# A change to a kernel

A Trainium2 kernel in Tile. Each change is traced through the code before it is run; then its result is given, and at the end why.

## The inputs

From the reference program:

~~~python
D_MODEL = 1024
BATCH = 1
SEQ = 512
DEPTH = 2
GRID_W = 64
CTX_LEN = 256
SSD_HEADS = 16
SSD_HEAD_DIM = 64
SSD_INNER = SSD_HEADS * SSD_HEAD_DIM
SSD_GROUPS = 2
SSD_STATE = 128
SSD_CONV = 5
SSD_CHUNK = 128
SSD_XBC = SSD_INNER + 2 * SSD_GROUPS * SSD_STATE
HG_HEADS = 8
HG_DK = 128
HG_DV = D_MODEL // HG_HEADS
HG_INNER_K = HG_HEADS * HG_DK
HG_INNER_V = HG_HEADS * HG_DV
HG_CHUNK = 64
IN_SIZES = (SSD_INNER, SSD_XBC, 2 * SSD_HEADS, HG_INNER_K, 2 * HG_INNER_K, HG_INNER_V, HG_INNER_V)
IN_TOTAL = sum(IN_SIZES)
MIX_OUT = SSD_INNER + HG_INNER_V
CONF_KERNEL = 31
D_FF = 2816
FFN_CONV = 3
N_EVEN = (DEPTH + 1) // 2
N_ODD = DEPTH // 2
ALPHA = (2 * DEPTH) ** 0.25
BETA = (8 * DEPTH) ** -0.25
EPS = 1e-5
F32 = jnp.float32
_first_inputs = first_inputs
_narrow_inputs = first_inputs
DEPTH_2 = 1
HEAD_DIM = 64
NSA_HEADS = 6
NSA_KV_HEADS = 2
NSA_GROUP = NSA_HEADS // NSA_KV_HEADS
RWKV_HEADS = 4
MOBA_HEADS = 6
D_NSA = NSA_HEADS * HEAD_DIM
CMP_LEN = 32
BIG = 1e9
def setup_inputs(seed=0):
    out = dict(first_inputs(seed))
    for name, value in second_inputs(seed + 1).items():
        if name != "x":
            out[name + "_2"] = value
    return out
def setup_inputs(seed=0):
    import zlib
    import numpy as np
    out = dict(_drawn_inputs(seed))
    spreads = {}
    factors = {'ssd_d': 8.0, 'nsa_cmp_pos_2': 2.858}
    for name, (base, spread) in spreads.items():
        noise = np.random.default_rng([zlib.crc32(name.encode()), seed]).standard_normal(out[name].shape)
        drawn = base * np.exp(spread * noise) if base else spread * noise
        out[name] = jnp.asarray(drawn.astype(out[name].dtype))
    for name, factor in factors.items():
        out[name] = (out[name] * factor).astype(out[name].dtype)
    return out
~~~

## The kernel

This version passes the check below. Parts that the changes do not touch are left out, as marked.

~~~python
import math
from contextlib import ExitStack, nullcontext
import itertools
import numpy as np
import concourse.bass as bass
import concourse.tile as tile
from concourse import mybir
F32 = mybir.dt.float32
F32R = mybir.dt.float32r
I32 = mybir.dt.int32
AF = mybir.ActivationFunctionType
OP = mybir.AluOpType
AX = mybir.AxisListType
P = 128
T = 512
TC = 256
# ... lines 17 to 35 left out
class Pack:
    def __init__(self):
        self.parts, self.at, self.n = [], {}, 0
    def add(self, name, a):
        self.at[name] = (self.n, a.shape[1])
        self.parts.append(a)
        self.n += a.shape[1]
def lay_out(i):
# ... lines 44 to 73 left out
    for nm, src in (("rmu", "mu"), ("rw0", "w0"), ("ra0", "a0"), ("rkk", "k_k"), ("rka", "k_a"), ("rrk", "r_k"),
                    ("rlw", "lnx_w"), ("rlb", "lnx_b")):
        pk.add(nm, _cols(g("rw_" + src)))
# ... lines 77 to 117 left out
    neg = np.float32(-1e30)
# ... lines 119 to 128 left out
class Norm:
# ... lines 130 to 135 left out
    def weights(self, pool, g, b):
# ... lines 137 to 148 left out
        nc.tensor.matmul(ps, K.cm("ones"), r, start=True, stop=True)
# ... lines 150 to 153 left out
    def tile(self, n, s, piv=(), free=False):
        K, nc = self.K, self.nc
        self.s.append(s)
        if self.mean:
            if n == 0:
                self.sh = sh = self.pool.tile([P, T], F32R, name="sh") if self.pool else K.t("sh", F32R)
                nc.scalar.copy(sh, s)
                pp = K.x("pp")
                nc.tensor.matmul(pp, K.mean128, sh, start=True, stop=True)
                self.piv = K.t("pv")
                nc.scalar.copy(self.piv, pp)
                for t in piv:
                    nc.gpsimd.tensor_sub(t, t, self.piv)
            if not free:
                nc.vector.tensor_sub(s, s, self.piv)
        q = K.t("q")
        nc.scalar.activation(q, s, AF.Square)
        G = nc.gpsimd
        if self.mean:
            self.plain(0, s, n)
        self.plain(3, q, n)
        if self.gb:
            self.weighed(1, s, n, 1)
            self.weighed(2, s, n, 2)
            self.weighed(4, q, n, 1)
# ... lines 179 to 206 left out
    def half(self, n, s, h):
        K, nc = self.K, self.nc
        mm = nc.tensor.matmul
        if h == 0 and len(self.s) < KD:
            self.s.append(s)
# ... lines 212 to 215 left out
        if n == self.n0:
            self.st[h] = K.x("st", (P, 2, 5))
            for i, j in enumerate(sorted(self.sums)):
# ... lines 219 to 231 left out
    def stats(self, h):
# ... lines 233 to 237 left out
        if not self.mean:
            nc.scalar.activation(ms, st[:, :, 3], AF.Sqrt, bias=K.epsc[:, self.eps:self.eps + 1], scale=1.0 / D)
# ... lines 240 to 243 left out
        V.scalar_tensor_tensor(ms, st[:, :, 3], 1.0 / D, ms, op0=OP.mult, op1=OP.subtract)
        nc.scalar.activation(ms, ms, AF.Sqrt, bias=K.epsc[:, self.eps:self.eps + 1])
# ... lines 246 to 248 left out
        if self.gb:
# ... lines 250 to 258 left out
            nc.scalar.activation(rs, v2, AF.Sqrt, bias=self.c[:, 2:3], scale=1.0 / D)
# ... lines 260 to 262 left out
    def spread(self, vs):
        K = self.K
        R = K.x("R", (P, len(vs), 256))
        for i, v in enumerate(vs):
            for c in range(2):
                self.nc.tensor.matmul(R[:, i, c * P:(c + 1) * P], v[:, c:c + 1].to_broadcast([P, P]), K.ident,
                                      start=True, stop=True)
        return [R[:, i] for i in range(len(vs))]
class Kern:
    def __init__(self, tc, ins, out, at, es, dbg=None):
# ... lines 273 to 283 left out
        self.psa = pool("psa", 1, bass.MemoryType.PSUM)
        self.aux = pool("aux", 3, bass.MemoryType.PSUM)
        self.consts()
    def pool(self, name, bufs, space=None, es=None, **kw):
        kw = dict(kw)
        if space is not None:
            kw["space"] = space
        return (es or self.es).enter_context(self.tc.tile_pool(name=name, bufs=bufs, **kw))
# ... lines 292 to 294 left out
    def consts(self):
# ... lines 296 to 299 left out
        self.ident = cst.tile([P, P], F32, name="ident")
        nc.gpsimd.memset(self.ident, 1.0)
        nc.gpsimd.affine_select(self.ident, self.ident, pattern=[[1, P]], base=0, channel_multiplier=-1,
# ... lines 303 to 315 left out
        self.identr = cst.tile([P, P], F32R, name="identr")
        nc.vector.tensor_copy(self.identr, self.ident)
# ... lines 318 to 321 left out
    def cm(self, name):
        j = ("le", "lt", "ge", "gt", "ones", "head", "su", "ui").index(name)
        return self.cmt[j // 4 * 4][:, j % 4]
# ... lines 325 to 348 left out
        mm = self.nc.tensor.matmul
        mm(acc, wl, xh, start=first, stop=False)
        mm(acc, wh, xh, start=False, stop=False)
        mm(acc, wh, xl, start=False, stop=last)
    def dense(self, w, n, kt, xh, xl, group=1, hook=None):
        accs = [self.acc() for _ in range(group)]
        for k0 in range(0, kt, 8):
            k1 = min(kt, k0 + 8)
            ws = []
            for g in range(group):
                ws.append(self.ready.pop() if self.ready else
# ... lines 360 to 376 left out
    def t(self, name, dt=F32):
        return self.tmp.tile([P, T], dt, name=name, tag="t", bufs=8)
# ... lines 379 to 388 left out
    def head_load(self, ws):
        r = []
        for i, w in enumerate(ws):
            self.soon = i in self.SOON_H
            r.append((self.acc(), *self.wload(w.rearrange("p k c -> p (k c)"), KD * P)))
        self.soon = 0
        return r
    def ahead(self, w):
        self.soon = self.SOON
        self.ready.append(self.wload(w.rearrange("p k c -> p (k c)"), KD * P))
# ... lines 399 to 406 left out
    def tail(self, norm, w, kt, xh, xl, resid, fin, nt, nxt=(), hook=None):
        ws, rs = {}, []
        for h, hs in enumerate(self.halves()):
# ... lines 410 to 427 left out
            rs.append(norm.stats(h))
# ... lines 429 to 434 left out
        for h, hs in enumerate(self.halves()):
# ... lines 436 to 439 left out
    def post_ln(self, norm, ab, g, b):
        nc = self.nc
        o = {}
        def fin(h, hs, rs, ns=range(KD)):
# ... lines 444 to 449 left out
            for n in ns:
# ... lines 451 to 454 left out
                nc.scalar.activation(t, s, AF.Identity, bias=B[:, n:n + 1], scale=A[:, n:n + 1])
# ... lines 456 to 460 left out
    def post_ln_rms(self, norm, g, b, gname):
        nc = self.nc
        o = {}
        def fin(h, hs, rs, ns=range(KD)):
# ... lines 465 to 468 left out
            for n in ns:
# ... lines 470 to 472 left out
                nc.scalar.activation(s, s, AF.Identity, bias=b[:, n:n + 1], scale=g[:, n:n + 1])
# ... lines 474 to 514 left out
    def ada_head(self, q):
        nc = self.nc
        pr = self.x("pr")
        for k in range(0, KD, 2):
# ... lines 519 to 521 left out
            for j in range(2):
                r = raw[:, j * 512:(j + 1) * 512]
                nc.tensor.matmul(pr[:2], self.sv[:, k + j], r, start=k + j == 0, stop=k + j == KD - 1)
# ... lines 525 to 529 left out
        row = self.t("adarow")
        nc.vector.tensor_copy(row[:2], pr[:2])
        for j in range(4):
            nc.tensor.transpose(pt[:, j], row[:2, j * P:(j + 1) * P], self.ident[:2, :2])
# ... lines 534 to 559 left out
    def ada_steps(self, gens):
        for q, f in enumerate(gens):
# ... lines 562 to 569 left out
    def fuse_mod(self, name, g, b, scale, shift):
        nc = self.nc
        ab = self.cst.tile([P, 16], F32, name=name)
        nc.vector.tensor_mul(ab[:, 0:8], g, scale)
        nc.vector.tensor_mul(ab[:, 8:16], b, scale)
        nc.vector.tensor_add(ab[:, 8:16], ab[:, 8:16], shift)
        return ab[:, 0:8], ab[:, 8:16]
    def modulated_inputs(self, first):
# ... lines 578 to 583 left out
        def load(half):
            for k in range(4 * half, 4 * half + 4):
# ... lines 586 to 592 left out
                for src, r in zip(("x", "ctx"), land[k]):
                    nc.sync.dma_start(r, self.i[src][:, k])
        def modulate(half):
            for k in range(4 * half, 4 * half + 4):
                for a, h, l in ((0, xh, xl), (1, ch, cl)):
                    r = land[k][a]
                    sc, sh = [self.hm[2 * b + half][:, a, k % 4:k % 4 + 1] for b in (1, 0)]
                    if a == 0:
                        nc.scalar.activation(r, r, AF.Identity, scale=sc, bias=sh)
# ... lines 602 to 642 left out
    def x(self, name="x", shape=(P, T)):
        return self.aux.tile(list(shape), F32, name=name, tag="x")
# ... lines 645 to 649 left out
                return e.value
    def par(self, a, every, b):
        done = used = 0
        for c in b:
            done += c
            while used * every < done and next(a, 0) is None:
                used += 1
    def ssd_dt(self, products):
# ... lines 658 to 667 stand in the diff
        self.wy = sp.tile([P, 4, M], F32, name="wy")
        self.dec = sp.tile([P, 4, M], F32, name="dec")
        a, c = self.drain(products)
        bias = self.col("dt_bias")[:M]
        xp = self.xbcp
        v = xp.tile([P, N], F32, name="dtv", tag="xbc", bufs=4)[:M]
        nc.vector.tensor_scalar(v[:, :T], a[:M], bias, None, op0=OP.add)
        nc.vector.tensor_scalar(v[:, T:], c[:M, :TC], bias, None, op0=OP.add)
        e = xp.tile([P, N], F32, name="dte", tag="xbc", bufs=4)[:M]
        u = xp.tile([P, N], F32, name="dtu", tag="xbc", bufs=4)[:M]
        nc.scalar.activation(e, v, AF.Abs)
        nc.scalar.activation(e, e, AF.Exp, scale=-1.0)
        nc.vector.tensor_scalar(u, e, 1.0, None, op0=OP.add)
        w = xp.tile([P, N], F32, name="dtw", tag="xbc", bufs=4)[:M]
        nc.vector.tensor_scalar(w, u, -1.0, None, op0=OP.add)
        nc.vector.tensor_sub(e, e, w)
        nc.scalar.activation(u, u, AF.Ln)
        nc.vector.tensor_add(u, u, e)
        nc.vector.scalar_tensor_tensor(v, v, 0.0, u, op0=OP.max, op1=OP.add)
        ea = sp.tile([M, 1], F32, name="ea")
        nc.scalar.activation(ea, self.col("a_log")[:M], AF.Exp)
# ... lines 689 to 702 stand in the diff
            for q in range(6):
                nc.tensor.transpose(pt[:, q], src[:, q * P:(q + 1) * P], self.ident[:M, :M])
            nc.vector.tensor_copy(dst, pt)
        pt = self.x("ptp", (P, 4, M))
        for q in range(4):
# ... lines 708 to 718 stand in the diff
        ones = self.cm("ones")
        for q in range(6):
            mm(pw[:, q, F], self.cm("gt"), at[:, q, F], start=True, stop=q != 4)
            if q == 4:
                mm(pw[:, q, F], ones, at[:, 5, F], start=False, stop=True)
            mm(pw[:, q, B], self.cm("lt"), at[:, q, B], start=True, stop=q != 5)
            if q == 5:
                mm(pw[:, q, B], ones, at[:, 4, B], start=False, stop=True)
        for q in range(4):
            mm(pw[:, 6 + q, F], self.cm("le"), at[:, q, F], start=True, stop=True)
            mm(pw[:, 6 + q, B], self.cm("ge"), at[:, q, B], start=True, stop=True)
        pd = self.x("pd", (P, 4, M))
        for q in range(4):
            mm(pd[:, q], ones, at[:, q], start=True, stop=True)
        for s in (F, B):
            nc.scalar.activation(self.ws[:, :, s], pw[:, 0:6, s], AF.Exp)
            nc.scalar.activation(self.wy[:, :, s], pw[:, 6:10, s], AF.Exp)
            nc.scalar.activation(self.dec[:, :, s], pd[:, :, s], AF.Exp)
            nc.vector.tensor_mul(self.ws[:, :, s], self.ws[:, :, s], self.dtt[:, :, s])
    def conv1(self, j, lat, ctx):
        nc = self.nc
        o = self.xbcp.tile([P, T + TC], F32, name="xbc", tag="xbc", bufs=4)
        for ps, o0, n in ((lat, 0, T), (ctx, T, TC)):
# ... lines 742 to 744 left out
            nc.scalar.activation(a, ps[:, :n], AF.Identity, bias=self.col("scb", j), scale=self.col("scw", 2 * 12 + j))
# ... lines 746 to 751 left out
    def ssd_inputs(self, g, sp):
# ... lines 753 to 756 left out
        bt = sp.tile([P, 6, P], F32, name="bt")
        for q0, n in ((0, 4), (4, 2)):
            pt = self.x("ptb")
            for q in range(n):
                nc.tensor.transpose(pt[:, q * P:(q + 1) * P], bT[:, (q0 + q) * P:(q0 + q + 1) * P], self.ident)
            nc.scalar.copy(bt[:, q0:q0 + n].rearrange("p a b -> p (a b)"), pt[:, :n * P])
        ct = sp.tile([P, T], F32, name="ct")
        nc.gpsimd.tensor_copy(ct, cT[:, :T])
        pc = self.x("pcb")
# ... lines 766 to 773 stand in the diff
            for q0, n in ((0, 4), (4, 2)):
                pt = self.x("ptx")
                for q in range(n):
                    nc.tensor.transpose(pt[:, q * P:(q + 1) * P], xT[:, (q0 + q) * P:(q0 + q + 1) * P], self.ident)
                nc.scalar.copy(xs[:, q0:q0 + n, j * P:(j + 1) * P], pt.rearrange("p (q c) -> p q c", c=P)[:, :n])
# ... lines 779 to 785 stand in the diff
        h3 = lambda v: v.rearrange("p (h c) -> p h c", c=64)
        y = self.y[g] = sp.tile([P, 4, 512], F32, name="y", bufs=1)
        for q in range(4):
            nc.gpsimd.tensor_mul(h3(y[:, q]), h3(xs[:, q]),
                                 self.dsk[:, 8 * g:8 * g + 8].unsqueeze(2).to_broadcast([P, 8, 64]))
        Ss = [sp.tile([P, 512], F32, name=f"S{d}", bufs=1) for d in range(2)]
        for d in range(2):
            pS = self.x("pS")
            for a, q in enumerate((4, 5)):
# ... lines 795 to 807 left out
                xw = self.t("xw")
                nc.vector.tensor_mul(h3(xw), h3(xs[:, q]), self.heads(self.ws, q, d, g))
                pS = self.x("pS")
                mm(pS, bt[:, q], xw, start=True, stop=True)
                nc.gpsimd.tensor_mul(h3(S), h3(S), self.heads(self.dec, q, d, g))
                nc.vector.tensor_add(S, S, pS)
        def part(h, w):
            py = self.x("py", (P, 4, 64))
            for q in range(4):
# ... lines 817 to 837 stand in the diff
                    part(*late)
                yield
            w = ws[0]
            nc.vector.tensor_add(w, w, ws[1])
            if not self.PYL:
                part(h, w)
            yield
            late = h, w
        if self.PYL:
            part(*late)
            yield
    def ssd_z(self, g, tile):
# ... lines 850 to 863 left out
        for q in range(4):
            z = tile()
            nc.scalar.activation(z, acc[q], AF.Silu)
            zs.append(z)
    def ssd_out(self, g):
        nc, sp = self.nc, self.ssdp
        y = self.y[g]
        ss = sp.tile([P, 4], F32, name="ss", bufs=2)
# ... lines 872 to 875 left out
        self.rsqrt(sp, ss, ss, 1.0 / 512, LN_EPS)
        for q in range(4):
            nc.vector.tensor_scalar(y[:, q], y[:, q], ss[:, q:q + 1], None, op0=OP.mult)
        for j in range(4):
            pt = self.x("pty")
            for q in range(4):
                nc.tensor.transpose(pt[:, q * P:(q + 1) * P], y[:, q, j * P:(j + 1) * P], self.ident)
            o = self.yc_tile()
            nc.scalar.activation(o, pt, AF.Identity, scale=self.col("ssd_nw", 4 * g + j))
# ... lines 885 to 892 left out
    def alt(self, t, first):
        def at(m, o=0, n=T):
            step = (T if first == 0 else -T) + m
            return bass.AP(tensor=t.tensor, offset=t.offset + first * T + o,
# ... lines 897 to 918 left out
    def hg_in(self, h):
# ... lines 920 to 922 left out
        for d in range(2):
            a, c = yield from self.dense2(i["wf"], 8 * d + h)
            nc.scalar.activation(f[:, d], a, AF.Sigmoid)
            nc.scalar.activation(kk[:, d], a, AF.Sigmoid, scale=-1.0)
            nc.scalar.activation(fc[:, d], c[:, :TC], AF.Sigmoid)
            nc.scalar.activation(kc[:, d], c[:, :TC], AF.Sigmoid, scale=-1.0)
# ... lines 929 to 934 left out
    def hg_head(self, h):
        nc, gp = self.nc, self.glap
        mm = nc.tensor.matmul
# ... lines 938 to 940 left out
        for d in range(2):
            sp = gp.tile([P, TC], F32, name="sp", bufs=1)
            rev = lambda a, o: bass.AP(tensor=a.tensor, offset=a.offset + o, ap=[a.ap[0], [-1, TC - 1]])
            if d == 0:
                nc.vector.memset(sp[:, TC - 1:], 1.0)
                nc.vector.tensor_tensor_scan(rev(sp, TC - 2), rev(fc[:, 0], TC - 1), self.zero.to_broadcast([P, TC - 1]), 1.0,
                                             op0=OP.mult, op1=OP.add)
            else:
                nc.vector.memset(sp[:, 0:1], 1.0)
                nc.vector.tensor_tensor_scan(sp[:, 1:], fc[:, 1, :TC - 1], self.zero.to_broadcast([P, TC - 1]), 1.0, op0=OP.mult,
                                             op1=OP.add)
            nc.gpsimd.tensor_mul(kc[:, d], kc[:, d], sp)
        pt = self.x("ptk")
        kt = gp.tile([P, 4, P], F32, name="kt", bufs=1)
        for d in range(2):
            for a in range(2):
                nc.tensor.transpose(pt[:, (2 * d + a) * P:(2 * d + a + 1) * P], kc[:, d, a * P:(a + 1) * P], self.ident)
# ... lines 958 to 970 left out
        pa = self.x("pa")
        for c in range(4):
            s = slice(c * P, (c + 1) * P)
            mm(pa[:, s], kcur[:, s], q[:, s], start=True, stop=True)
        nc.vector.tensor_mul(A, pa.rearrange("p (c t) -> p c t", t=P),
                             self.ident.unsqueeze(1).to_broadcast([P, 4, P]))
# ... lines 977 to 989 left out
        while m <= 64:
            pa = self.x("pa")
            for c in range(4):
                s = slice(c * P, (c + 1) * P)
                mm(pa[:, s], kcur[:, s], self.alt(qq, 1)(m, c * P, P), start=True, stop=True)
            nc.vector.copy_predicated(A2.rearrange("p (c t) -> p c t", t=P), self.lvl(m), pa.rearrange("p (c t) -> p c t", t=P))
            np_ = T // (2 * m)
            def half(t, o0, o1, e=m):
                return bass.AP(tensor=t.tensor, offset=t.offset + o0, ap=[t.ap[0], [T + o1 - o0, 2], [2 * m, np_], [1, m]])
            def sib(o0, o1):
                st = tv.ap[1][0]
                return bass.AP(tensor=tv.tensor, offset=tv.offset + o0,
# ... lines 1002 to 1016 left out
        for c in range(3):
            nc.tensor.transpose(pt[:, c * P:(c + 1) * P], kk[:, 0, c * P:(c + 1) * P], self.ident)
        k2 = gp.tile([P, 3, P], F32, name="k2f", bufs=1)
        nc.scalar.copy(k2, pt[:, :384].rearrange("p (a b) -> p a b", b=P))
        kt2.append(k2)
        pt = self.x("ptk2")
        for c in range(1, 4):
            nc.tensor.transpose(pt[:, (c - 1) * P:c * P], kk[:, 1, c * P:(c + 1) * P], self.ident)
        k2 = gp.tile([P, 3, P], F32, name="k2b", bufs=1)
        nc.scalar.copy(k2, pt[:, :384].rearrange("p (a b) -> p a b", b=P))
        kt2.append(k2)
        yield
        st = [[None] * 4, [None] * 4]
        for d in range(2):
            cur = s0[:, d]
            order = list(range(4)) if d == 0 else [3, 2, 1, 0]
            for n, c in enumerate(order):
# ... lines 1034 to 1051 left out
        p3 = lambda v: v.rearrange("p (c t) -> p c t", t=P)
        nc.vector.tensor_reduce(rs, p3(sq), axis=AX.X, op=OP.add)
        self.rsqrt(gp, rs, rs, 1.0 / P, LN_EPS)
        o = self.t("o")
        nc.vector.tensor_mul(p3(o), p3(po), rs.unsqueeze(2).to_broadcast([P, 4, P]))
# ... lines 1057 to 1059 left out
        for c in range(4):
            nc.tensor.transpose(pt[:, c * P:(c + 1) * P], o[:, c * P:(c + 1) * P], self.ident)
        y = self.yc_tile()
        nc.vector.scalar_tensor_tensor(y, pt, self.col("hg_nw", h), sg, op0=OP.mult, op1=OP.mult)
        self.put_yc(8 + h, y, nc.gpsimd)
        yield
    def lvl(self, m):
        j = int(math.log2(m))
        return self.lv[:, j].bitcast(I32).unsqueeze(1).to_broadcast([P, 4, P])
    SSD_EVERY = (2.4, 3.0)
    HG_EVERY = 2.2
# ... lines 1071 to 1076 stand in the diff
        right = dict(side="right", reuse_waits="tile")
        left = dict(reuse_waits="tile")
        self.ycd = self.pool("ycd", 1, bass.MemoryType.DRAM).tile([P, 12, T], F32, name="ycd")
        self.ycat = self.pool("ycat", 1, es=es, **right)
        self.yc, self.sin, self.y, self.zs, self.v, self.hin = {}, {}, {}, {}, {}, {}
        self.ctxp = self.pool("ctxp", 1, es=esc, **right)
        ess = ExitStack()
        self.ssdp = self.pool("ssdp", 1, es=ess, **right)
        self.xbcp = self.pool("xbcp", 1, es=esx, **left)
        pa = self.pool("ssda", 1, es=esa, **left)
        pb = self.pool("ssdb", 1, es=ess, **right)
        chain = lambda *g: (c for x in g for c in x)
        dt, s0 = self.dense2(self.i["wdt"], 0, 48), self.ssd_inputs(0, pa)
# ... lines 1090 to 1096 stand in the diff
        self.drain(self.ssd_out(0))
        esa.close()
# ... lines 1099 to 1105 stand in the diff
        self.drain(self.ssd_z(1, lambda: self.t("z")))
        self.drain(self.ssd_out(1))
        ess.close()
        esg.close()
        self.gbufs = 2
        self.glap = self.pool("glapb", 1, es=esg, **left)
        raw = lambda: self.glap.tile([P, T], F32, name="adaraw", bufs=2)
        ada = self.ada_steps([self.ada_rest(0, 4 + q, raw) for q in range(8)])
        def inputs(h):
            if h < 8:
                for n, c in enumerate(chain(self.hg_v(h // 2) if h % 2 == 0 else (), self.hg_in(h))):
# ... lines 1117 to 1135 left out
    def mix_split(self, k):
        nc = self.nc
        op, bufs = (self.outp, 7) if k < 15 else (self.outq, 1)
# ... lines 1139 to 1146 left out
        self.yh.append(a)
        self.yl.append(b)
    def mix_first(self, raw):
# ... lines 1150 to 1155 left out
        for n in range(self.FIRST):
            a = self.acc()
            self.mix_pre.append(a)
# ... lines 1159 to 1171 left out
    def mix_out(self):
# ... lines 1173 to 1181 left out
        for n, a in enumerate(self.mix_pre):
# ... lines 1183 to 1217 left out
    def conformer(self, xh, xl, x, pre):
# ... lines 1219 to 1230 left out
        for a in range(UB):
# ... lines 1232 to 1234 left out
            us.append(up)
# ... lines 1236 to 1242 left out
        def diag(n, j):
            dgs[n, j] = o = []
            for v in (w(j, n), wlo[:, j * 8 + n:j * 8 + n + 1]):
                d = cp.tile([P, P], F32R, name="dg", bufs=self.DG_BUFS)
                nc.scalar.activation(d, self.ident, AF.Identity, scale=v)
                o.append(d)
        def tap(pc, n, j, s, f):
            uh, ul = uhl[n]
            d = dgs[n, j]
            nc.tensor.matmul(pc, d[0], ul[:, s], start=f, stop=False)
            nc.tensor.matmul(pc, d[0], uh[:, s], start=False, stop=False)
            nc.tensor.matmul(pc, d[1], uh[:, s], start=False, stop=False)
        seq = [c for n in range(KD) for c in (8 + n, n)]
        ws = dict(zip(seq[3:], self.ready))
# ... lines 1257 to 1271 left out
        def glu(n, pg, pa):
            g = self.t("gate")
            nc.scalar.activation(g, pg, AF.Sigmoid, bias=self.col("cb1", 8 + n))
            up = us[n % UB]
            nc.vector.scalar_tensor_tensor(up[:, c15:c15 + T], pa, self.col("cb1", n), g, op0=OP.add, op1=OP.mult)
# ... lines 1277 to 1280 left out
            built.append(n)
        def inputs():
            accs = {}
            late = []
            for i, c in enumerate(seq):
                if i < 3:
                    accs[c] = pre.pop(0)
# ... lines 1288 to 1303 left out
                if i % 2:
# ... lines 1305 to 1307 left out
                    else:
                        late.append(f)
# ... lines 1310 to 1312 left out
        def bank(n):
            pc = self.x("pc")
            for j in range(self.TAPS_PE[n]):
                tap(pc, n, j, slice(j, j + T), j == 0)
                more(1)
                next(st, 0)
            if self.TAPS_PE[n] or n > 1:
                nc.tensor.matmul(pc, less, norm.sh, start=not self.TAPS_PE[n], stop=True)
            banks[n] = pc
        def conv(n):
# ... lines 1323 to 1328 left out
            pc = banks[n]
            pl, ts = None, []
            def scaled(k):
                if k < np_:
                    t = cp.tile([P, T], F32, name="ptap", bufs=4)
                    nc.scalar.activation(t, at(31 - np_ + k), AF.Copy, scale=w(31 - np_ + k, n))
                    ts.append(t)
            scaled(0)
            m = nv - 3
            for j in range(nv):
# ... lines 1339 to 1342 left out
                if j == 0 and n < 2:
                    nc.vector.tensor_scalar(pc, at(j), w(j, n), None, op0=OP.mult)
                else:
                    nc.vector.scalar_tensor_tensor(pc, at(j0 + j), w(j0 + j, n), pc, op0=OP.mult, op1=OP.add)
# ... lines 1347 to 1353 left out
            nc.vector.scalar_tensor_tensor(cvs[n], pc, self.col("cdb", n), pl, op0=OP.add, op1=OP.add)
# ... lines 1355 to 1366 left out
        def more(n):
            for _ in range(n):
                if order:
                    diag(*order.pop(0))
# ... lines 1371 to 1374 left out
        with self.tc.manual_schedule():
            for i, _ in enumerate(inputs()):
# ... lines 1377 to 1390 left out
            for n in whole:
                pc = self.acc()
                for j in range(31):
                    tap(pc, n, j, slice(j, j + T), j == 0)
                    more(1)
                    next(st, 0)
                nc.tensor.matmul(pc, less, norm.sh, start=False, stop=True)
                nc.scalar.activation(cvs[n], pc, AF.Identity, bias=self.col("cdb", n))
# ... lines 1399 to 1404 left out
        for h in range(2):
            pc = self.acc()[:, :T // 2]
            for j in range(31):
                tap(pc, n, j, slice(hs[h].start + j, hs[h].start + j + 256), j == 0)
            nc.tensor.matmul(pc, less, norm.sh[:, hs[h]], start=False, stop=True)
            nc.scalar.activation(cvs[n][:, hs[h]], pc, AF.Identity, bias=self.col("cdb", n))
            norm.half(n, cvs[n], h)
            rs.append(norm.stats(h))
# ... lines 1413 to 1415 left out
        for h, hs in enumerate(self.halves()):
            R, MR = rs[h]
            for n in range(KD):
# ... lines 1419 to 1421 left out
                nc.scalar.activation(s, s, AF.Silu, bias=self.col("clb", n), scale=self.col("clg", n))
# ... lines 1423 to 1435 left out
        for n in range(KD - nt):
            pd = pre.pop(0) if pre else self.dense(w2, n, KD, hh, hl)[0]
# ... lines 1438 to 1443 left out
    def rsqrt(self, pool, o, v, scale, eps):
# ... lines 1445 to 1448 left out
        V.tensor_scalar(x, v, scale, eps, op0=OP.mult, op1=OP.add)
# ... lines 1450 to 1472 left out
    def rwmix(self, o, j):
        nc = self.nc
        ps = self.pre.pop(0) if self.pre else self.dense(self.i["wrw"], j, KD, self.xh, self.xl)[0]
        nc.scalar.activation(o, ps, AF.Identity, scale=self.omu[:, j:j + 1])
        nc.vector.scalar_tensor_tensor(o[:, 1:], ps[:, :T - 1], self.col("rmu", j), o[:, 1:], op0=OP.mult, op1=OP.add)
    def rwkv_prep(self, hp):
        nc, rp = self.nc, self.rwp
        mm = nc.tensor.matmul
# ... lines 1481 to 1495 left out
        nc.scalar.activation(lw, p1, AF.Sigmoid, bias=self.col("rw0", hp))
        a = self.t("a")
        nc.scalar.activation(a, p2, AF.Sigmoid, bias=self.col("ra0", hp))
        for c in range(8):
            s = slice(c * 64, c * 64 + 64)
            V.tensor_tensor_scan(cu[:, s], self.ones.to_broadcast([P, 64]), lw[:, s], 0.0, op0=OP.mult, op1=OP.add)
        G.tensor_sub(lw, cu, lw)
        sq = self.t("sq")
        nc.scalar.activation(sq, k, AF.Square, scale=self.col("rkk", hp))
        pn = self.x("pn")
        mm(pn, self.cm("head"), sq, start=True, stop=True)
# ... lines 1507 to 1516 left out
        mm(pb, self.cm("head"), u, start=True, stop=True)
        ex = self.t("ex")
        nc.scalar.activation(ex, cu, AF.Exp, scale=-W2)
        nc.scalar.activation(bt, cu, AF.Exp, scale=W2)
        nc.scalar.activation(ar[:, 0], lw, AF.Exp, scale=-W2)
# ... lines 1522 to 1528 left out
        for n, (nm, src) in enumerate((("v", v), ("al", ar[:, 0]), ("b", bt), ("kt", k))):
            pt = self.x("ptr")
            for b in range(4):
                nc.tensor.transpose(pt[:, b * P:(b + 1) * P], src[:, b * P:(b + 1) * P], self.ident)
            o = rp.tile([P, 4, P], F32, name=f"tok{nm}{hp}")
            nc.scalar.copy(o, pt.rearrange("p (a b) -> p a b", b=P))
            tok[nm] = o
        V.tensor_mul(v, pb, v)
        return ar, bt, k, v, tok
    def rwkv_inv(self, pr, b):
        nc = self.nc
        mm = nc.tensor.matmul
# ... lines 1541 to 1543 left out
        bc = lambda m: m.unsqueeze(1).to_broadcast([P, 4, P])
        mat = lambda n: self.resp.tile([P, 4, P], F32, name=n, tag="res", bufs=10)
        lv = lambda j: bc(self.lv[:, j].bitcast(I32))
        su, ui = self.cm("su"), self.cm("ui")
        s = slice(b * P, (b + 1) * P)
        NT, MT, PT, QT = [mat(n) for n in ("NT", "MT", "PT", "QT")]
        for i, (p, h) in enumerate(hd):
            ar, bt, kt = pr[p][:3]
# ... lines 1552 to 1558 left out
        nc.scalar.copy(Tm, bc(self.ident))
        for j in range(6):
            Y = self.rwny[:, j % 2]
            py = self.x("pyy", (P, 4, P))
            for i in range(4):
                if j == 0:
                    nc.tensor.transpose(py[:, i], NT[:, i], self.ident)
# ... lines 1566 to 1572 left out
            for i in range(4):
                nc.tensor.transpose(pt[:, i], Tm[:, i], self.ident)
# ... lines 1575 to 1582 left out
    def rwkv_state(self, pr, b):
        nc, rp = self.nc, self.rwp
        mm = nc.tensor.matmul
# ... lines 1586 to 1588 left out
        tk = lambda nm, p, b, h, tp=slice(0, P): pr[p][4][nm][tp, b, hs[h]]
# ... lines 1590 to 1599 left out
        for i, (p, h) in enumerate(hd):
            mm(pm[:, i], MT[:, i], pr[p][4]["v"][:, b], start=True, stop=True)
# ... lines 1602 to 1605 left out
        for i, (p, h) in enumerate(hd):
# ... lines 1607 to 1610 left out
        for i, (p, h) in enumerate(hd):
# ... lines 1612 to 1617 left out
        for c in range(2):
# ... lines 1619 to 1621 left out
            for z in range(2):
                for p in range(2):
                    l = t1[:, p] if z == 0 else pr[p][0][:, 1, b * P:(b + 1) * P]
# ... lines 1625 to 1627 left out
            if b < 3 or c < 1:
                pS = self.x("pSr", (P, 2, P))
                for p in range(2):
                    tok = pr[p][4]
# ... lines 1632 to 1636 left out
                for h, e in zip(hs, (V, nc.gpsimd)):
                    e.tensor_mul(new[h, :, h], sw[h], self.wc[h, :, 2 * b + c:2 * b + c + 1].to_broadcast([64, 2, 64]))
# ... lines 1639 to 1641 left out
        for i, (p, h) in enumerate(hd):
            mm(po[:, i], QT[:, i], pr[p][4]["v"][:, b], start=True, stop=False)
# ... lines 1644 to 1647 left out
    def rwkv_blocks(self, pr):
        self.rwny = self.wp.tile([P, 2, 4, P], F32, name="rwny", tag="wl", bufs=3)
        yield from self.rwkv_inv(pr, 0)
        for b in range(4):
            st = self.rwkv_state(pr, b)
            next(st)
            nx = self.rwkv_inv(pr, b + 1) if b < 3 else iter(())
            for n, _ in enumerate(nx):
# ... lines 1656 to 1660 left out
            if b % 2:
                while self.y2 is None:
                    yield
                yield from self.rwkv_out(pr, b // 2)
                self.rw_half = b // 2
    def rwkv_out(self, pr, half):
        nc, rp = self.nc, self.rwp
        mm = nc.tensor.matmul
# ... lines 1669 to 1674 left out
        bc = lambda v: v.rearrange("p (q a) -> p q a", q=2).unsqueeze(3).to_broadcast([P, 2, 4, 64])
# ... lines 1676 to 1685 left out
        for hp in range(2):
            bv = pr[hp][3][:, hs]
            o = self.oall[:, hp, hs]
            pt = self.x("pto")
            for b in range(2):
                nc.tensor.transpose(pt[:, b * P:(b + 1) * P], o[:, b * P:(b + 1) * P], self.ident)
# ... lines 1692 to 1698 left out
    def att_ft(self, j, nm):
# ... lines 1700 to 1706 left out
        if nm[:2] in ("mk", "ks", "kw"):
            o = []
            for j in range(2):
# ... lines 1710 to 1713 left out
                o.append(t)
        else:
            o = (self.ring("mq") if nm[0] == "m" else self.t(nm + "T") if nm in ("kc", "vc") else
                 self.attp.tile([P, T], F32, name="ft" + nm))
            nc.scalar.copy(o, ps)
        self.ft[nm] = o
# ... lines 1720 to 1760 left out
    def compress_in(self, is_v, src):
# ... lines 1762 to 1764 left out
        for g in range(2):
# ... lines 1766 to 1768 left out
            for a in range(2):
                zi = bass.AP(tensor=z.tensor, offset=z.offset + 16 * a, ap=[z.ap[0], [2, 8], [16, 31]])
                nc.vector.tensor_add(zp[a][:, :, g], zi, pos[:, 8 * a:8 * a + 8].unsqueeze(2).to_broadcast([P, 8, 31]))
        return zp
    def compress(self, zp):
        nc, ap = self.nc, self.attp
        mm = nc.tensor.matmul
# ... lines 1776 to 1789 left out
        for j in range(4):
            nc.tensor.transpose(pt[:, 62 * j:62 * j + 62], hid[:, j * P:(j + 1) * P], self.ident[:62, :62])
# ... lines 1792 to 1812 left out
    def att_unit(self, tb, qk, one, v, gate, out, add=False):
# ... lines 1814 to 1820 left out
        for j, (q, h, k) in enumerate(qk):
# ... lines 1822 to 1826 left out
            nc.tensor.matmul(p[:, tb * P:], self.identr, self.mneg, start=False, stop=True, skip_group_check=True)
            ps.append(p)
# ... lines 1829 to 1836 left out
        for j in range(2):
# ... lines 1838 to 1840 left out
            nc.scalar.activation(e, ps[j], AF.Exp, bias=mx[:, j:j + 1], scale=0.125, accum_out=sm[:, j:j + 1])
            es.append(e)
# ... lines 1843 to 1847 left out
        for j0 in range(0, 2, m):
            p = self.acc()
            for j in range(j0, j0 + m):
                for b in range(tb + 1):
                    s = slice((j - j0) * w + b * P, (j - j0) * w + (b + 1) * P)
                    nc.tensor.transpose(p[:, s], es[j][:, b * P:(b + 1) * P], self.ident)
                    tt.append((j0 // m, s))
# ... lines 1855 to 1861 left out
        for i, (t, s) in enumerate(tt):
            j, b = divmod(i, tb + 1)
# ... lines 1864 to 1874 left out
    def att_cmp(self, tb, out, add):
# ... lines 1876 to 1878 left out
        for g in range(2):
# ... lines 1880 to 1886 left out
            nc.tensor.matmul(s3, self.identr, self.mcmp[:, tb:tb + 1].to_broadcast([P, 3, 32]), start=True, stop=False,
# ... lines 1888 to 1893 left out
            nc.vector.tensor_sub(e3, s3, mx.unsqueeze(2).to_broadcast([P, 3, 32]))
            nc.scalar.activation(e[:, :96], e[:, :96], AF.Exp, scale=0.125)
# ... lines 1896 to 1899 left out
            nc.vector.tensor_mul(e3, e3, sm.unsqueeze(2).to_broadcast([P, 3, 32]))
            for r in range(3):
                nc.tensor.transpose(p[:32, r * P:(r + 1) * P], e3[:, r], self.ident)
            t = self.t("ceT")
            nc.scalar.copy(t[:32, :384], p[:32, :384])
            tt.append(t)
            yield 1
        p = self.acc()
        for h in range(6):
            g, r = divmod(h, 3)
# ... lines 1910 to 1917 left out
    def att_norm(self, j, tbs, yas):
# ... lines 1919 to 1922 left out
        for a, ya in enumerate(yas):
# ... lines 1924 to 1926 left out
        if tbs[0] == 3:
            nc.scalar.activation(ss, ss, AF.Sqrt, bias=self.epsc[:, 1:2], scale=1.0 / 64)
# ... lines 1929 to 1932 left out
        for a, (tb, ya) in enumerate(zip(tbs, yas)):
            ts = slice(tb * P, (tb + 1) * P)
            y3 = h3(ya.rearrange("p a b -> p (a b)"))
            nc.vector.tensor_mul(y3, y3, ss[:, 6 * a:6 * a + 6].unsqueeze(2).to_broadcast([P, 6, 64]))
            p = self.acc()
            for c in range(3):
                nc.tensor.transpose(p[:, c * P:(c + 1) * P], ya[:, c], self.ident)
            for c in range(3):
                h, l = self.y2[5 * j + c]
                g = self.col(("nog", "mog")[j], c)
                nc.scalar.activation(h[:, ts], p[:, c * P:(c + 1) * P], AF.Copy, scale=g)
                nc.vector.scalar_tensor_tensor(l[:, ts], p[:, c * P:(c + 1) * P], g, h[:, ts], op0=OP.mult,
                                               op1=OP.subtract)
            yield 1
    def pipe(self, g):
        yield from self.stage(g)
        if len(self.late) > 1:
            yield from self.late.pop(0)
        if self.late:
            yield from self.stage(self.late[0])
        self.late.append(g)
# ... lines 1954 to 1958 left out
    def flush(self):
        if len(self.late) > 1:
            yield from self.late.pop(0)
        if self.late:
            yield from self.late.pop(0)
    def attention(self):
# ... lines 1965 to 1970 left out
        pieces = [self.att_ft(j, nm) for j, nm in ((8, "mq1"), (11, "mk1"), (9, "mq2"), (12, "mk2"), (5, "kc"), (6, "vc"),
                                                   (3, "ks"), (4, "kw"), (0, "q0"), (1, "q1"), (2, "q2"))] + [self.att_tok(1)]
        zp = []
        def filling():
            for f in pieces:
                yield from f
            for v in range(2):
                zp.append(self.compress_in(v, ft["vc" if v else "kc"]))
# ... lines 1979 to 1982 left out
        for n in range(3):
            while f"mk{n}" not in ft:
                yield next(fill)
            for tb in range(4):
                ts = slice(tb * P, (tb + 1) * P)
                q = self.att_q(ft[f"mq{n}"][:, ts], self.t)
                for c in self.pipe(self.att_unit(tb, [(q, j, ft[f"mk{n}"][j]) for j in range(2)], False,
# ... lines 1990 to 2007 left out
        for tb in range(4):
            ts = slice(tb * P, (tb + 1) * P)
            if 0 < tb < 3:
                ya.append(ya_tile())
            for i in range(6):
                r, g = divmod(i, 2)
# ... lines 2014 to 2017 left out
                yield from self.pipe(self.att_unit(tb, [(q, g, ft[nm][g]) for nm in ("ks", "kw")], True,
# ... lines 2019 to 2038 left out
    def wout_half(self, h):
# ... lines 2040 to 2042 left out
        for n in range(KD):
# ... lines 2044 to 2046 left out
            for j, k in enumerate((5, 6, 7, 3, 4, 0, 1, 2)):
# ... lines 2048 to 2055 left out
    def mixer2(self, x, xh, xl, pre):
        nc = self.nc
        self.xh, self.xl, self.pre = xh, xl, pre
        xs = self.pool("xsp", 1, bass.MemoryType.DRAM).tile([P, KD, T], F32, name="xs")
# ... lines 2060 to 2073 left out
        pr = [self.rwkv_prep(hp) for hp in range(2)]
# ... lines 2075 to 2077 left out
        rw = self.rwkv_blocks(pr)
# ... lines 2079 to 2083 left out
        for cost in self.attention():
            done += cost
            owed += cost / self.RW_EVERY[self.y2 is not None]
            while owed > 0 and next(rw, 0) is None:
# ... lines 2088 to 2102 left out
        for _ in rw:
# ... lines 2104 to 2116 left out
        rs.append(norm.stats(1))
        hd = self.head_load([self.i["wup2"][n] for n in (KF, 0, KF + 1)])
        for h, hs in enumerate(self.halves()):
# ... lines 2120 to 2124 left out
    def glu_ffn(self, x, xh, xl, pre):
# ... lines 2126 to 2131 left out
        for j in range(KF):
            pg = pre.pop(0) if pre else self.dense(w, KF + j, KD, xh, xl)[0]
            pu = pre.pop(0) if pre else self.dense(w, j, KD, xh, xl)[0]
# ... lines 2135 to 2260 left out
~~~

## The check

Each version is built for the chip and then run in the instruction-level simulator with its race detector on. The run must end, and the outputs must be finite and agree with the reference within bounds. A version can fail by a data race, a semaphore race, a deadlock, NaN or inf, wrong values, a read of memory that it has not written, or a refusal by the build. The simulator fills memory that was never written with NaN and refuses most reads of bytes that still belong to an earlier tile. Tile gives a tile its slot at its first write; tiles of one tag take their slots in the order in which the code first writes them, while other ready work may be reordered; a deadlock over slots is found when the kernel is built.

## Change 1, to the kernel above

~~~diff
--- before.py
+++ after.py
@@ -658,10 +658,7 @@
         nc, sp = self.nc, self.ssdp
         N = T + TC
         M = 48
-        self.rwhl = sp.tile([P, T], F32R, name="rwhl")
-        self.rsel = sp.tile([P, M], F32R, name="rsel")
-        for j in range(2):
-            nc.vector.tensor_copy(self.rsel[64 * j:64 * j + 64], self.ident[0:64, :M])
+        self.rwd = self.pool("rwd", 1, bass.MemoryType.DRAM).tile([M, T], F32, name="rwd")
         self.dtt = sp.tile([P, 6, M], F32, name="dtt")
         self.pcol = sp.tile([P, 4, M], F32, name="pcol")
         self.ws = sp.tile([P, 6, M], F32, name="ws")
@@ -689,14 +686,12 @@
         al = e
         nc.vector.tensor_scalar(al, v, ea, -1.0, op0=OP.mult, op1=OP.mult)
         rw = self.t("rw")
-        nc.vector.memset(rw[32:64], 0.0)
-        rwm, rw = rw[0:64], rw[:M]
+        rw = rw[:M]
         for q in range(4):
             s = slice(q * P, (q + 1) * P)
             nc.vector.tensor_tensor_scan(rw[:, s], self.cm("ones")[:M], al[:, s], 0.0, op0=OP.mult, op1=OP.add)
         nc.vector.tensor_sub(rw[32:48], rw[32:48], al[32:48, :T])
-        nc.scalar.copy(self.rwhl[0:64], rwm)
-        nc.vector.tensor_sub(self.rwhl[64:128], rwm, self.rwhl[0:64])
+        nc.sync.dma_start(self.rwd, rw)
         at = sp.tile([P, 6, M], F32, name="at")
         for src, dst in ((v, self.dtt), (al, at)):
             pt = self.x("ptd", (P, 6, M))
@@ -708,11 +703,10 @@
             nc.tensor.transpose(pt[:, q], rw[:, q * P:(q + 1) * P], self.ident[:M, :M])
         nc.vector.tensor_scalar(self.pcol[:, :, 0:32], pt[:, :, 0:32], -1.0, None, op0=OP.mult)
         nc.vector.tensor_copy(self.pcol[:, :, 32:48], pt[:, :, 32:48])
-        self.smask = []
-        for d, nm in enumerate(("le", "ge")):
-            mk = sp.tile([P, P], F32R, name=f"smask{d}")
-            nc.vector.tensor_scalar(mk, self.cm(nm), -1.0, (1e30, -1e30)[d], op0=OP.add, op1=OP.mult)
-            self.smask.append(mk)
+        ld = sp.tile([P, 4, M], F32, name="ld")
+        nc.vector.tensor_scalar(ld, self.dtt[:, 0:4], 1e-37, None, op0=OP.max)
+        nc.scalar.activation(ld, ld, AF.Ln)
+        nc.vector.tensor_add(self.pcol, self.pcol, ld)
         pw = self.x("pw", (P, 10, M))
         mm = nc.tensor.matmul
         F, B = slice(0, 16), slice(32, 48)
@@ -766,8 +760,10 @@
         for q in range(4):
             s = slice(q * P, (q + 1) * P)
             nc.tensor.matmul(pc[:, s], bT[:, s], cT[:, s], start=True, stop=True)
-        cb = sp.tile([P, T], F32, name="cb")
-        nc.scalar.copy(cb, pc)
+        cb = [sp.tile([P, T], F32, name=f"cb{d}") for d in range(2)]
+        p3 = lambda v: v.rearrange("p (c t) -> p c t", t=P)
+        for c, nm in zip(cb, ("le", "ge")):
+            nc.vector.tensor_mul(p3(c), p3(pc), self.cm(nm).unsqueeze(1).to_broadcast([P, 4, P]))
         xs = sp.tile([P, 6, 512], F32, name="xs")
         for j in range(4):
             xT = self.conv1(4 * g + j, *(yield from self.dense2(w, 4 * g + j)))
@@ -779,7 +775,7 @@
         self.sin[g] = bt, ct, cb, xs
     def heads(self, v, q, d, g):
         return v[:, q, 32 * d + 8 * g:32 * d + 8 * g + 8].unsqueeze(2).to_broadcast([P, 8, 64])
-    def ssd_group(self, g):
+    def ssd_group(self, g, tile):
         nc, sp = self.nc, self.ssdp
         bt, ct, cb, xs = self.sin[g]
         mm = nc.tensor.matmul
@@ -817,21 +813,26 @@
                 mm(py[:, q], w[:, q * P:(q + 1) * P], xs[:, q, h * 64:(h + 1) * 64], start=True, stop=True)
             yh = y[:, :, h * 64:(h + 1) * 64]
             nc.vector.tensor_add(yh, yh, py)
+        rows = []
+        def row(i):
+            if i < 16:
+                h, d = divmod(i, 2)
+                r = 32 * d + 8 * g + h
+                rows.append(tile())
+                nc.sync.dma_start(rows[-1], self.rwd[r:r + 1].to_broadcast([P, T]))
+        for i in range(self.ROWS):
+            row(i)
         late = None
         for h in range(8):
             ws = []
             for d in range(2):
                 r = 32 * d + 8 * g + h
-                pr = self.x("pr")
-                mm(pr, self.rsel[:, r:r + 1].to_broadcast([P, P]), self.rwhl, start=True, stop=False)
-                mm(pr.rearrange("p (c t) -> p c t", t=P), self.identr,
-                   self.smask[d].unsqueeze(1).to_broadcast([P, 4, P]), start=False, stop=True)
-                e = self.t("e")
+                e = rows.pop(0)
+                row(2 * h + d + self.ROWS)
                 for q in range(4):
                     s = slice(q * P, (q + 1) * P)
-                    nc.scalar.activation(e[:, s], pr[:, s], AF.Exp, bias=self.pcol[:, q, r:r + 1], scale=(1.0, -1.0)[d])
-                    nc.vector.scalar_tensor_tensor(e[:, s], e[:, s], self.dtt[:, q, r:r + 1], cb[:, s], op0=OP.mult,
-                                                   op1=OP.mult)
+                    nc.scalar.activation(e[:, s], e[:, s], AF.Exp, bias=self.pcol[:, q, r:r + 1], scale=(1.0, -1.0)[d])
+                nc.vector.scalar_tensor_tensor(e, e, 1e30, cb[d], op0=OP.min, op1=OP.mult)
                 ws.append(e)
                 chunk(h // 2, d) if h % 2 == 0 else None
                 if self.PYL and late and d == self.PYL - 1:
@@ -1071,6 +1072,7 @@
     HY = 1
     KY = 1
     PYL = 2
+    ROWS = 2
     def mixer(self):
         nc = self.nc
         es, esc, esx, esa, esg = [ExitStack() for _ in range(5)]
@@ -1090,7 +1092,7 @@
         self.modulated_inputs([dt, s0])
         self.ssd_dt(dt)
         self.drain(s0)
-        s = self.ssd_group(0)
+        s = self.ssd_group(0, lambda: pa.tile([P, T], F32, name="er", bufs=4))
         xt = lambda: self.xbcp.tile([P, T + TC], F32, name="z", tag="xbc", bufs=4)[:, :T]
         self.par(s, self.SSD_EVERY[0], chain(self.ssd_inputs(1, pb), self.ssd_z(0, xt)))
         self.drain(s)
@@ -1099,7 +1101,7 @@
         esx.close()
         self.gbufs = 1
         self.glap = self.pool("glapa", 1, es=esg, **left)
-        s = self.ssd_group(1)
+        s = self.ssd_group(1, lambda: self.t("e"))
         hg = lambda h: chain(self.hg_in(h), (1.0 for _ in self.hg_head(h)))
         self.par(s, self.SSD_EVERY[1], chain(self.hg_v(0), hg(0), hg(1)))
         self.drain(s)
~~~

### Trace

1. Hunks in order.
 - ssd_dt head: `rwhl`, `rsel` and their copies go; DRAM tile `rwd` [48, 512] is added.
 - ssd_dt middle: the memset of `rw[32:64]` and the high/low split go; a sync DMA stores `rw[:48]` to `rwd`.
 - ssd_dt tail: `smask` goes; `ld` [P,4,48] = Ln(max(dt, 1e-37)) is added into `pcol`.
 - ssd_inputs: `cb` becomes two masked tiles, `cb0` and `cb1`, read from PSUM `pc`.
 - ssd_group: `pr` (tag "x") and its two matmuls go; each `e` now arrives by a broadcast DMA; one scalar_tensor_tensor of 512 columns replaces four.
 - mixer: `ROWS = 2`; group 0 uses `er` in `pa`, bufs 4; group 1 uses tag "t", bufs 8.

2. Is every byte of `rw` written before the store? The scan writes `rw[:, s]` for q = 0..3, columns 0..511, on partitions 0..47, since `rw = rw[:M]` with M = 48. The removed memset served rows 48..63, which only `rwm` read. The transposes read `[:M]`. No unwritten row is left, and all 48 rows of `rwd` are stored.

3. Row indices: `r = 32 * d + 8 * g + h`. First, g=0 i=0: r=0. Middle, i=7: h=3, d=1, r=35. Last, g=1 i=15: r=47. All lie below 48. The loop pops the tile for 2h+d, and `row(2h+d+2)` appends the one two ahead. Entry i=0,1 come from the prefetch; at h=7 the calls are row(16) and row(17), which the `if i < 16` drops. Sixteen pops meet sixteen appends, in the same order.

4. Is the DRAM read ordered after the DRAM write? The Trainium skill's DMA page says two DMAs on the same queue are not ordered and that the completion semaphore must be waited on. Both transfers name the tile `self.rwd`, a pool tile whose accesses are tracked, so a read after write carries a semaphore wait. The source `self.rwd[r:r+1].to_broadcast([P, T])` repeats a source row; the same page allows a source to repeat and forbids only repeated destinations. The destination is [128,512] fp32 with 2 KiB runs, few descriptors.

5. Does the algebra hold? Forward: row value c_t, `pcol` = -c_s + ln dt_s, scale 1: exp(c_t - c_s)·dt_s. Backward: row value is the exclusive sum, scale -1, `pcol` positive plus ln dt. The old code multiplied by `dtt[:, q, r]` on partition s; ln dt is taken from `self.dtt[:, 0:4]` on the same partition and column. `dtt` is copied from `ptd` before `ld`; both `pcol` slices are written before the add, and 0:32 with 32:48 cover all 48 columns. This matches.

6. Masks: the old additive mask was `(cm - 1)` times ±1e30, laid as [s, t] per chunk. The new one multiplies `pc` by the same `cm(nm)`, same names for d=0 and d=1, same axes. Kept entries are exact, dropped ones are 0.

7. Can the unmasked exponent overflow? For a dropped forward entry, c_t - c_s is positive and may approach the chunk's total decay. With 128 steps this can pass 88, so `activation(..., AF.Exp)` may give +inf. The next instruction is `scalar_tensor_tensor(e, e, 1e30, cb[d], op0=OP.min, op1=OP.mult)`: min gives 1e30, times 0 gives 0. Kept exponents are non-positive plus ln dt, so the clamp never changes them. No inf·0 is formed. The printed check asks for finite outputs; the inf lives only in `e` between two instructions. Whether an intermediate inf is itself reported remains a residual doubt, as does the actual size of the decay (the drawn dt_bias and a_log are not shown).

8. Does Ln see zero? The clamp 1e-37 is above the smallest normal 1.18e-38, so ln is about -85. Columns 16:32 hold softplus of padding values, finite as before. Closed.

9. Operands: `tensor_mul(p3(c), p3(pc), cm...)` has one PSUM input and one SBUF input, fp32 SBUF output; VectorE may take one tensor from PSUM. The STT has two SBUF inputs, both from partition 0, so no quadrant mismatch. The store's `rw` is SBUF and DRAM is its target; no PSUM goes to DMA. fp32 to fp32, so HWDGE needs no cast.

10. Slots in group 0, `er` bufs 4. i=0 and 1: slots 2 and 3 are free. i=2 (h=1,d=0): tile 4 needs a free slot, and tile 1, read by the add ending head 0, gives it one. i=3 (h=1,d=1): tile 5 needs a free slot, and tile 0, which is head 0's `w`, read by `part(*late)` at h=1, d=1, can give it one. Does that part depend on tile 5? It needs `w`, `xs` and a `py` slot; code before it touches tiles 2 and 3, already loaded. So tile 5's DMA can just land after the part. At h=7 nothing is requested. No cycle.

11. Slots in group 1, tag "t" bufs 8. At (h, d=1) with h even: rows 2h+2 and 2h+3, current 2h+1, `ws[0]` 2h, late 2h-2, and `xw`: at least six. Formerly at least four. `part` needs a `py` slot of tag "x", behind `pS`, which needs `xw`; so `xw` must obtain a slot. At most two remain for hg_v, hg_in and hg_head. The printed hg_head work uses `glap` tiles for kt, k2 and sp, and takes "t" for `o` near its end. The lines defining sq and others are left out, so this cannot be counted fully; the printed part fits within 8.

12. Tag "x", 3 slots: removing `pr` lowers demand. The removed matmuls take no wait that others relied on, as each remaining reader is tracked by tile.

13. Space per partition at group 0: +8192 for `er`, +2048 in `pa` and +2048 in `pb` for the second `cb`, +768 for `ld`; minus 2048 `rwhl`, 192 `rsel`, 1024 `smask`. Net about +9.8 KB. The other pools are partly left out, so the total cannot be formed.

14. Pool nesting: `rwd` is a DRAM pool entered on `self.es`, as `ycd` is, and outlives the SBUF pools closed earlier. `pa` closes at `esa.close()` after group 0 has drained, while group 1 uses tag "t". No `er` use remains past it.

15. Weighing: no certain fault stands. The riskiest new access is the broadcast load from `rwd`, closed by tile tracking of `self.rwd`; the overflow is closed by `op0=OP.min`. The remaining doubts are SBUF space at group 0, the "t" slots in group 1, and an intermediate inf. The forecast is a pass.

Verdict before the run: it passes the check (chance of passing: 74 in 100).

### Result

The version produced NaN or inf.

~~~text
NonfiniteError: dt.float32@er_1419_set:[[512, 128], [1, 128]]_acted has 450 nonfinite elements, 2.74658203125%
~~~

## Trying a fix

Step 7 found the overflow but counted on `op0=OP.min`. `er_1419` is group 0's `e`; the check stops at the `AF.Exp` write, before that min. Its view is one 128 by 128 chunk: 450 of 16384 is 2.74658203125%. The exponent itself needs a bound, in both directions.

~~~diff
--- before.py
+++ after.py
@@ -832,6 +832,8 @@
                 for q in range(4):
                     s = slice(q * P, (q + 1) * P)
-                    nc.scalar.activation(e[:, s], e[:, s], AF.Exp, bias=self.pcol[:, q, r:r + 1], scale=(1.0, -1.0)[d])
-                nc.vector.scalar_tensor_tensor(e, e, 1e30, cb[d], op0=OP.min, op1=OP.mult)
+                    nc.vector.tensor_scalar(e[:, s], e[:, s], self.pcol[:, q, r:r + 1], (60.0, -60.0)[d],
+                                            op0=(OP.add, OP.subtract)[d], op1=(OP.min, OP.max)[d])
+                nc.scalar.activation(e, e, AF.Exp, scale=(1.0, -1.0)[d])
+                nc.vector.tensor_mul(e, e, cb[d])
                 ws.append(e)
                 chunk(h // 2, d) if h % 2 == 0 else None
~~~

Forward forms min(e + pcol, 60); backward forms max(e - pcol, -60) and negates it, so `Exp` gets at most 60 and writes about 1.1e26, which the zeros of `cb[d]` remove. Kept exponents are a non-positive decay plus ln dt, far below 60. No tile or slot is added. Four more VectorE instructions per row only shift timing. What remains is a second fault the early stop hid, such as a race on `rwd` or a value error. Chance of passing: 88 in 100.

The patched version passed the check.

The pass confirms that bounding the exponent removes the stop, that group 1 meets none either, and that no race on `rwd` and no value outside the bounds showed behind it; the patched version was not run on a chip. The patch cures the fault. `rwd`, the broadcast rows and the masked `cb` stay. It gives up the single VectorE instruction per `e`: there are now five, where change 1 had one, while four activations become one.

## Why change 1 failed

The rule that decides, shown by the message, is that a nonfinite result of an activation (`_acted`) stops the run, whatever the next instruction makes of it. Before the change `smask` put dropped entries at -1e30 for d=0, and at +1e30 under scale -1 for d=1, so Exp gave 0 there.

On a chip (not run) likely only the checker objects: the code's min would turn inf into 1e30, and times 0 that is 0.

The trace in hindsight. Step 7 went wrong in its weighing. It found the right instruction and said the Exp "may give +inf", then set it aside because "The printed check asks for finite outputs; the inf lives only in `e` between two instructions". It kept a residual doubt about a report of an intermediate inf and weighed it too low. The printed check also lists "NaN or inf" as a failure of its own, without limiting it to the outputs.

The code also hinted that large exponents were expected. The removed mask acted before Exp, and a min at 1e30 does work only where the exponent passes about 69. Step 15 then called the overflow "closed by `op0=OP.min`", which closes only the product with zero, not the tile written before it. The decay size was unprinted, yet step 7 had already judged that 128 steps can pass 88.

The row indices of step 3, the `er` slots of step 10 in that they form no cycle, and the net 9792 bytes of step 13 hold. The patched version keeps all three.

To carry over. When a change moves a causal mask from before an Exp to after it, and the exponent of a dropped entry can pass about 88, bound that exponent before the Exp. A min in the following instruction leaves an inf in the tile, and this checker reports it there.
